# A change to a kernel

A Trainium2 kernel in raw Bass. Each change is traced through the code before it is run; then its result is given, and at the end why.

## The inputs

From the reference program:

~~~python
D_MODEL = 1024
BATCH = 1
SEQ = 256
DEPTH = 2
CHUNK = 64
Q_BLOCK = 128
A_HEADS = 8
A_HEAD_DIM = 64
IDX_HEADS = 4
IDX_DIM = 64
TOPK_MAX = 256
B_HEADS = 4
B_HEAD_DIM = 64
C_HEADS = 8
C_HEAD_DIM = 64
REL_BUCKETS = 32
REL_MAX_DIST = 128
D_FF = 2816
N_EXPERTS = 8
TOP_K_EXPERTS = 2
D_FF_EXPERT = 3584
EPS = 1e-6
SUBLN_EPS = 1e-5
A_WIDTH = A_HEADS * A_HEAD_DIM
B_WIDTH = B_HEADS * 2 * B_HEAD_DIM
C_WIDTH = C_HEADS * C_HEAD_DIM
BRANCH_WIDTHS = (A_WIDTH, B_WIDTH, C_WIDTH)
MIX_WIDTH = A_WIDTH + B_WIDTH + C_WIDTH
N_BRANCHES = 3
IN_SIZES = (A_WIDTH, A_WIDTH, A_WIDTH,
            IDX_HEADS * IDX_DIM, IDX_DIM, IDX_HEADS,
            B_WIDTH, B_WIDTH, B_WIDTH,
            C_WIDTH, C_WIDTH, C_WIDTH,
            N_BRANCHES * D_MODEL)
IN_WIDTH = sum(IN_SIZES)
N_DENSE = (DEPTH + 1) // 2
N_MOE = DEPTH // 2
kernel_name = "hybrid_dsa_diff_stickbreak_moe_block"
_drawn_inputs = setup_inputs
def setup_inputs(seed: int = 0) -> dict:
    key = jax.random.key(seed)
    ks = jax.random.split(key, 24)
    nrm = jax.random.normal
    f32 = jnp.float32
    w_br = jnp.concatenate(
        [nrm(ks[7 + j], (DEPTH, w, D_MODEL), f32) * w ** -0.5 for j, w in enumerate(BRANCH_WIDTHS)],
        axis=1)
    return {
        "x": nrm(ks[0], (BATCH, SEQ, D_MODEL), f32),
        "c": nrm(ks[1], (BATCH, D_MODEL), f32),
        "w_ada": nrm(ks[2], (DEPTH, D_MODEL, 6 * D_MODEL), f32) * 0.5 * D_MODEL ** -0.5,
        "b_ada": nrm(ks[3], (DEPTH, 6 * D_MODEL), f32) * 0.02,
        "norm1_g": 1.0 + 0.02 * nrm(ks[4], (DEPTH, D_MODEL), f32),
        "norm2_g": 1.0 + 0.02 * nrm(ks[5], (DEPTH, D_MODEL), f32),
        "w_in": nrm(ks[6], (DEPTH, D_MODEL, IN_WIDTH), f32) * D_MODEL ** -0.5,
        "w_br": w_br,
        "w_out": nrm(ks[10], (DEPTH, D_MODEL, D_MODEL), f32) * D_MODEL ** -0.5,
        "rel_bias": nrm(ks[11], (REL_BUCKETS, A_HEADS + B_HEADS), f32) * 0.5,
        "lam_params": nrm(ks[12], (DEPTH, 4, B_HEAD_DIM), f32) * 0.1,
        "subln_g": 1.0 + 0.02 * nrm(ks[13], (DEPTH, 2 * B_HEAD_DIM), f32),
        "ffn_w1": nrm(ks[14], (N_DENSE, D_MODEL, D_FF), f32) * D_MODEL ** -0.5,
        "ffn_w3": nrm(ks[15], (N_DENSE, D_MODEL, D_FF), f32) * D_MODEL ** -0.5,
        "ffn_w2": nrm(ks[16], (N_DENSE, D_FF, D_MODEL), f32) * D_FF ** -0.5,
        "router_w": nrm(ks[17], (N_MOE, D_MODEL, N_EXPERTS), f32) * D_MODEL ** -0.5,
        "router_b": nrm(ks[18], (N_MOE, N_EXPERTS), f32) * 0.01,
        "moe_w1": nrm(ks[19], (N_MOE, N_EXPERTS, D_MODEL, D_FF_EXPERT), f32) * D_MODEL ** -0.5,
        "moe_w3": nrm(ks[20], (N_MOE, N_EXPERTS, D_MODEL, D_FF_EXPERT), f32) * D_MODEL ** -0.5,
        "moe_w2": nrm(ks[21], (N_MOE, N_EXPERTS, D_FF_EXPERT, D_MODEL), f32) * D_FF_EXPERT ** -0.5,
        "final_g": 1.0 + 0.02 * nrm(ks[22], (D_MODEL,), f32),
    }
def setup_inputs(seed=0):
    import zlib
    import numpy as np
    out = dict(_drawn_inputs(seed))
    spreads = {}
    factors = {'norm1_g': 4.492,
     'norm2_g': 2.927,
     'lam_params': 3.734,
     'subln_g': 7.828,
     'router_b': 23.502,
     'final_g': 7.994}
    for name, (base, spread) in spreads.items():
        noise = np.random.default_rng([zlib.crc32(name.encode()), seed]).standard_normal(out[name].shape)
        drawn = base * np.exp(spread * noise) if base else spread * noise
        out[name] = __import__('jax').numpy.asarray(drawn.astype(out[name].dtype))
    for name, factor in factors.items():
        out[name] = (out[name] * factor).astype(out[name].dtype)
    return out
~~~

## The kernel

This version passes the check below. Parts that the changes do not touch are left out, as marked.

~~~python
import math
from contextlib import ExitStack
import numpy as np
import concourse.bass as bass
from concourse import mybir
F32 = mybir.dt.float32
F32R = mybir.dt.float32r
I32 = mybir.dt.int32
U32 = mybir.dt.uint32
ACT = mybir.ActivationFunctionType
ALU = mybir.AluOpType
AX_X = mybir.AxisListType.X
P = 128
D = 1024
S = 256
NT = S // P
KD = D // P
L = 2
# ... lines 19 to 25 left out
BUCKETS, MAX_DIST = 32, 128
F_DENSE, F_MOE, EXPERTS = 2816, 3584, 8
FB = 256
NF_DENSE, NF_MOE = F_DENSE // FB, F_MOE // FB
MAX_JOBS = EXPERTS + (2 * S) // (P + 1)
# ... lines 31 to 39 left out
def bucket_runs():
    half, exact = BUCKETS // 2, BUCKETS // 4
# ... lines 42 to 44 left out
    large = exact + (np.log(nf / np.float32(exact)) / np.float32(math.log(MAX_DIST / exact))
                     * np.float32(half - exact)).astype(np.int32)
    b = np.where(rel > 0, half, 0) + np.where(n < exact, n, np.minimum(large, half - 1))
    cuts = [0] + [i for i in range(1, len(b)) if b[i] != b[i - 1]] + [len(b)]
# ... lines 49 to 61 stand in the diff
def plan():
    g, s, at_g, at_s, order = 0, 0, {}, {}, []
    def put(key):
        nonlocal g, s
        at_g[key] = g
        g += 1
        if key[0] != "ada":
            at_s[key] = s
            s += 1
        order.append(key)
    base = {}
    for m in range(ADA_FIRST):
        for half in range(2):
            put(("ada", m, half))
    for l in range(L):
# ... lines 77 to 85 stand in the diff
        if l == 0:
            g, s = g + 3 * NF_DENSE, s + 3 * NF_DENSE
    return at_g, at_s, base, order
AT_G, AT_S, FFN_BASE, ORDER = plan()
KEY_AT = {g: key for key, g in AT_G.items()}
JOB_SIXES = 3 * NF_MOE // 6
# ... lines 92 to 107 left out
def rest(*_):
# ... lines 109 to 115 left out
def bank_plan():
    ready, free, first = [], [], {}
    signals = 0
    def put(key, name, counts, last_ht=None):
        nonlocal signals
        first[key] = len(free)
        for i, n in enumerate(counts):
            free.append((name, n))
            if last_ht is not None and i == len(counts) - 1:
                ready.append(("split_used", AT_S[last_ht] + 1))
            else:
                signals += 1
                ready.append(("proj_ready", signals))
# ... lines 129 to 147 left out
assert sum(n for _, n in SLOTS) == 38
# ... lines 149 to 163 left out
def build(nc, x, c, w_ada, b_ada, norm1_g, norm2_g, w_in, w_br, w_out, rel_bias, lam_params, subln_g, ffn_w1,
          ffn_w3, ffn_w2, router_w, router_b, moe_w1, moe_w3, moe_w2, final_g, out, rel_rows, rel_skew):
    with ExitStack() as ctx:
        def sb(name, shape, dt=F32):
            return ctx.enter_context(nc.sbuf_tensor(name, shape, dt))
        def sem(name):
            return ctx.enter_context(nc.semaphore(name))
# ... lines 171 to 180 left out
        vv = sb("vv", [P, 2, NT, 512])
# ... lines 182 to 187 left out
        gate = sb("gate", [P, NT, 512])
        gate_flat = gate[:, :, :].rearrange("p t n -> p (t n)")
        grow = sb("grow", [P, D])
# ... lines 191 to 195 left out
        before = sb("before", [P, P])
        ramp = sb("ramp", [P, P])
# ... lines 198 to 207 left out
        def vec(n):
            cut[0] += n
            assert cut[0] <= 512
            return small[:, cut[0] - n:cut[0]]
# ... lines 212 to 214 left out
        ssq, msq, rs, rt = vec(NT), vec(NT), vec(NT), vec(NT)
        mx, nmx, sums, rec = vec(8), vec(8), vec(8), vec(8)
        b_ssq, b_msq, b_rs, b_rt = vec(NT), vec(NT), vec(NT), vec(NT)
# ... lines 218 to 224 stand in the diff
        over, over_no, over_sel, junk8 = (vec(8) for _ in range(4))
        w12 = vec(4)
        job_pos = vec((MAX_JOBS + 1) * NT).rearrange("p (j t) -> p j t", t=NT)
# ... lines 228 to 234 stand in the diff
        def lo_slot(i):
# ... lines 236 to 241 stand in the diff
        one_hot_w = flat[:, 1280:1536].rearrange("p (t n) -> p t n", t=2)
        spread = flat[:, 1536:1792].rearrange("p (t n) -> p t n", t=2)
        qk_flat = qk[:, :, :, :, :].rearrange("p a b c n -> p (a b c n)")
        lam_rows = qk_flat[:, 0:512].rearrange("p (l v n) -> p l v n", l=L, v=4)
# ... lines 246 to 252 stand in the diff
        cur_ready = sem("cur_ready")
        ada_used = sem("ada_used")
        hi_ready = sem("hi_ready")
        lo_ready = sem("lo_ready")
# ... lines 257 to 262 stand in the diff
        bias_ready = sem("bias_ready")
        consts = sem("consts")
# ... lines 265 to 273 left out
        ada_done = sem("ada_done")
        proj_ready = sem("proj_ready")
        act_emptied = sem("act_emptied")
        x_added = sem("x_added")
# ... lines 278 to 293 left out
        av_ready = sem("av_ready")
        b_ssq_ready, b_msq_ready, b_rs_raw, ob_ready, ob_t = (sem(n) for n in (
            "b_ssq_ready", "b_msq_ready", "b_rs_raw", "ob_ready", "ob_t"))
        o_hi_ready, o_lo_ready = sem("o_hi_ready"), sem("o_lo_ready")
# ... lines 298 to 304 left out
        router_ps = sem("router_ps")
        router_e = sem("router_e")
        router_d = sem("router_d")
        sel_ready = sem("sel_ready")
        pos_ps = sem("pos_ps")
        jobs_ready = sem("jobs_ready")
# ... lines 311 to 338 left out
        def _(sp):
            def load(key):
# ... lines 341 to 343 left out
                if before_it is None and g >= RAW:
                    sp.wait_ge(lo_ready, FFN_BASE[0][1] + g - RAW - FFN_BASE[0][0] + 1)
                elif before_it is not None and before_it[0] == "ada":
                    sp.wait_ge(ada_used, 2 * before_it[1] + before_it[2] + 1)
                elif before_it is not None:
                    sp.wait_ge(lo_ready, AT_S[before_it] + 1)
                dst = raw[:, slot].rearrange("p (k n) -> p k n", k=4)
                src = source(key).rearrange("(k p) n -> p k n", p=P)
                for h in range(2):
                    sp.dma_start(dst[:, 2 * h:2 * h + 2], src[:, 2 * h:2 * h + 2]).then_inc(raw_in[slot], 16)
            def feed_forward(g0, s0, w1, w3, w2, nf, sixes=0):
                w2_blocks = w2.rearrange("(f k p) n -> f p k n", k=2, p=P)
                def room(n, more):
                    sp.wait_ge(lo_ready, count_of(nth(s0 + n, sixes + more)) - RAW + 1)
                def w13(n, f, half, more=0):
                    room(n, more)
                    slot = (g0 + n) % RAW
                    dst = raw[:, slot].rearrange("p (k w n) -> p k w n", k=4, w=2)
                    for w, wt in enumerate((w1, w3)):
                        src = wt[half * 512:half * 512 + 512, bass.ts(f, FB)].rearrange("(k p) n -> p k n", p=P)
                        sp.dma_start(dst[:, :, w], src).then_inc(raw_in[slot], 16)
                def w2_part(n, f, more=0):
                    room(n, more)
                    slot = (g0 + n) % RAW
                    dst = raw[:, slot].rearrange("p (k n) -> p k n", k=2)
                    for k in range(2):
                        sp.dma_start(dst[:, k], w2_blocks[f, :, k]).then_inc(raw_in[slot], 16)
                for half in range(2):
                    w13(half, 0, half)
                def step(f):
                    for half in range(2):
                        w13(3 * f[0] - 1 + half, number(f), half, f[1])
                    w2_part(3 * f[0] + 1, number(less(f, 1)), f[1])
                step(blk(1))
                pairs = (nf - 2) // 2
                with sp.Fori(0, pairs) as i:
                    step(blk(2, i))
                    step(blk(3, i))
                for n in range(2 + 2 * pairs, nf):
                    step(blk(n))
                w2_part(3 * nf - 1, nf - 1)
            sp.dma_start(c_rows, c.rearrange("b (k p) -> (b k) p", p=P)).then_inc(c_in, 16)
            for l in range(L):
                r = 64 * l
                sp.dma_start(vec_rows[r:r + 48, :], b_ada[l].rearrange("(k p) -> k p", p=P)).then_inc(vec_in, 16)
                sp.dma_start(vec_rows[r + 48:r + 56, :], norm1_g[l].rearrange("(k p) -> k p", p=P)).then_inc(vec_in, 16)
                sp.dma_start(vec_rows[r + 56:r + 64, :], norm2_g[l].rearrange("(k p) -> k p", p=P)).then_inc(vec_in, 16)
            sp.dma_start(xs[:, :, :], x[0].rearrange("(t p) d -> p t d", p=P)).then_inc(x_in, 16)
            for key in ORDER:
# ... lines 393 to 407 stand in the diff
        @block.gpsimd
        def _(pool):
            pool.dma_start(tab[:, :], rel_bias.rearrange("b h -> h b"), allow_slow_non_contiguous=True).then_inc(tab_in, 16)
            pool.dma_start(qk_flat[:, 0:512], lam_params.rearrange("l v n -> (l v n)").partition_broadcast(P)).then_inc(lam_in, 16)
            pool.dma_start(sub_flat, subln_g.rearrange("l n -> (l n)").partition_broadcast(P)).then_inc(sub_in, 16)
            pool.dma_start(grow[:, :], b_ada[0, 2 * D:3 * D].partition_broadcast(P)).then_inc(grow_in, 16)
            pool.dma_start(rw[:, :, :], router_w[0].rearrange("(k p) e -> p k e", p=P)).then_inc(rw_in, 16)
            pool.dma_start(rb, router_b[0].partition_broadcast(P)).then_inc(rb_in, 16)
# ... lines 416 to 427 left out
            for a, z, b in runs:
                pool.tensor_scalar(rel_row[:, a:z], cmask[0:HEADS + BHEADS, 0:z - a], tab[:, b:b + 1], None,
                                   ALU.add).then_inc(rel_made, 1)
            pool.wait_ge(rel_made, len(runs))
            pool.affine_select(out=cmask[:, :], in_=cmask[:, :], compare_op=ALU.is_gt, fill=NEG, base=P,
                               pattern=[[-1, S]], channel_multiplier=1).then_inc(consts, 1)
# ... lines 434 to 436 left out
            pool.dma_start(bass.AP(tensor=rel_skew.tensor, offset=0, ap=[[width + 1, P], [1, width]]),
                           bass.AP(tensor=rel_rows.tensor, offset=0, ap=[[0, P], [1, width]])).then_inc(rel_skewed, 16)
            pool.wait_ge(rel_skewed, 16)
            pool.dma_start(bias[:, :, :], bass.AP(tensor=rel_skew.tensor, offset=P - 1,
                                                  ap=[[width, P], [REL, HEADS + BHEADS], [1, S]])).then_inc(bias_in, 16)
            pool.wait_ge(bias_ready, 1)
            for l in range(L):
                pool.wait_ge(mask_ready, 2 * (l + 1))
                for h in range(HEADS):
                    if h >= 2:
                        pool.wait_ge(logits_used, 20 * l + 4 + h - 1)
# ... lines 448 to 458 stand in the diff
            steps = [0]
            def link(ins):
                steps[0] += 1
                ins.then_inc(act_step, 1)
                act.wait_ge(act_step, steps[0])
# ... lines 464 to 470 left out
            def norm(n):
                if n:
                    act.wait_ge(x_added, 4 * n)
# ... lines 474 to 480 left out
            def h_split(n):
                for kp in range(4):
                    act.wait_ge(h_ready, 4 * n + kp + 1)
                    act.activation(act_hi[:, 2 * kp:2 * kp + 2], h_tmp[:, kp % 2].rearrange("p (k n) -> p k n", k=2),
                                   ACT.Copy).then_inc(h_hi, 1)
            def empty(l, n):
                for j in range(2):
                    r = FIRST_R[("in", l, n)] + j
                    bank = ps[r % 3]
                    pair = bank[:, :].rearrange("p (k n) -> p k n", k=2)
                    written(act, r)
                    if n >= 10:
                        if n > 10:
                            act.wait_ge(merged, 12 * l + 2 * (n - 11) + j + 1)
                        act.activation(gate[:, j], bank[:, :], ACT.Sigmoid).then_inc(act_emptied, 1)
                    elif n == 3 and j == 0:
                        act.activation(qi[:, :, :], pair, ACT.Copy).then_inc(act_emptied, 1)
                    elif n == 3:
                        act.activation(ki[0:64, :], bank[0:64, 0:S], ACT.Copy)
                        act.activation(wi_t[64:128, :], bank[64:128, 0:S], ACT.Copy)
                        act.activation(ki[64:128, :], bank[64:128, S:2 * S], ACT.Copy).then_inc(act_emptied, 1)
                    else:
                        mixer = (n > 3) + (n > 6)
                        part = n - (0, 4, 7)[mixer]
                        if part == 2:
                            act.activation(vv[:, mixer % 2, j, :], bank[:, :], ACT.Copy).then_inc(act_emptied, 1)
# ... lines 507 to 529 left out
            def copy_pt(l, u):
# ... lines 531 to 534 left out
                if tn >= 2:
                    act.wait_ge(av_ready, tn - 1)
# ... lines 537 to 565 left out
            def feed_forward(T, g0, s0, nf, sixes=0, loops=0, between=(), done=None):
# ... lines 567 to 607 left out
            for l in range(L):
                hts = mixer_hts(l)
# ... lines 610 to 641 left out
                if l == 0:
                    h_split(1)
                    feed_forward(NT, *FFN_BASE[0], NF_DENSE)
                    split(mixer_hts(1)[0])
# ... lines 646 to 653 stand in the diff
                    ins = act.activation(gath[:, k], ps[6 + b][:, P * (k % 4):P * (k % 4) + P], ACT.Identity,
                                         bias=mods[:, 1, 2, k:k + 1], scale=mul_col[:, k:k + 1])
                ins.then_inc(gath_ready, 1)
# ... lines 657 to 660 left out
            def do_job(job, done=None):
                act.wait_ge(split_used, count_of(nth(FFN_BASE[1][1] - 2, JOB_SIXES * job)))
# ... lines 663 to 665 left out
                feed_forward(1, *FFN_BASE[1], NF_MOE, JOB_SIXES * job, job,
                             between=(rest, rest, rest, rest, lambda: copy_spread(job), rest,
                                      lambda: gathered(job + 1, 0), lambda: gathered(job + 1, 1)), done=done)
# ... lines 669 to 674 stand in the diff
            norm(4)
        @block.vector
        def _(dve):
            steps = [0]
            def link(ins):
                steps[0] += 1
                ins.then_inc(dve_step, 1)
                dve.wait_ge(dve_step, steps[0])
            def split_lo(g, s, ring=LO):
# ... lines 684 to 686 left out
                dve.tensor_tensor(lo_slot(slot_of(s, ring)), raw[:, slot_of(g, RAW)], hi[:, slot_of(s, HI)].bitcast(F32),
                                  ALU.subtract).then_inc(lo_ready, 1)
            def split(key):
                split_lo(nth(AT_G[key]), nth(AT_S[key]))
            stored = [0]
            def ada_store(m):
                stored[0] = m + 1
# ... lines 694 to 701 stand in the diff
                    dve.tensor_tensor(mods[:, l, v, 4 * (n % 2):4 * (n % 2) + 4], ps[MISC][:, 0:4],
                                      vec_cols[:, 64 * l + 4 * n:64 * l + 4 * n + 4], ALU.add).then_inc(ada_done, 1)
            def ada(m, half):
                g = AT_G[("ada", m, half)]
                if half == 0 and stored[0] < m:
                    ada_store(m - 1)
                dve.wait_ge(raw_in[g % RAW], 32 * (g // RAW + 1))
                wt = raw[:, g % RAW].rearrange("p (k n) -> p k n", k=4)
                for k in range(4):
                    col = c_col[:, 4 * half + k:4 * half + k + 1]
                    if half == 0 and k == 0:
                        ins = dve.tensor_scalar(ada_acc[:, :], wt[:, k], col, None, ALU.mult)
                    else:
                        ins = dve.scalar_tensor_tensor(ada_acc[:, :], wt[:, k], col, ada_acc[:, :], ALU.mult, ALU.add)
                    if k < 3:
                        link(ins)
                ins.then_inc(ada_used, 1)
                dve.wait_ge(ada_used, 2 * m + half + 1)
# ... lines 720 to 724 left out
            def norm(n, l=0, which=0):
                dve.wait_ge(ssq_ready, 2 * n + 2)
                dve.tensor_scalar(msq, ssq, 1.0 / D, EPS, ALU.mult, ALU.add).then_inc(msq_ready, 1)
# ... lines 728 to 734 left out
                col = 64 * l + 48 + 8 * which
                link(dve.scalar_tensor_tensor(mul_col, mods[:, l, 2 * which + 1], 1.0, vec_cols[:, col:col + 8],
                                              ALU.add, ALU.mult))
# ... lines 738 to 743 stand in the diff
                                      act_hi[:, 2 * kp:2 * kp + 2].bitcast(F32), ALU.subtract).then_inc(h_lo, 1)
                for kp in range(4):
                    r = FIRST_R[("norm", l, which)] + kp
# ... lines 747 to 757 stand in the diff
                        low(kp - 1)
                if split_it:
                    low(3)
            def topk(l, t):
# ... lines 762 to 767 left out
                dve.tensor_scalar(amask[:, P * t:P * t + n], sc, 0.5 * TAKEN, NEG, ALU.is_gt, ALU.mult).then_inc(mask_ready, 1)
# ... lines 769 to 800 left out
            def softmax_first(l, u):
                kind, h = UNITS[u]
                bank = ps[4 + u % 2]
                dve.wait_ge(logits_ready, NU * l + u + 1)
                buffer_free(l, u)
                if kind == "c":
                    z = work[:, 3 * (h % 2)]
                    dve.scalar_tensor_tensor(z[:, 0:P], bank[:, 0:P], SCALE, cmask[:, P:S], ALU.mult, ALU.add)
                    dve.scalar_tensor_tensor(z[:, P:UNIT], bank[:, P:UNIT], SCALE, cmask[:, :], ALU.mult,
                                             ALU.add).then_inc(z_ready, 1)
                    return
                buf, q = work[:, u % 4], 2 * (u % 4)
                if kind == "a":
                    dve.wait_ge(biasm_ready, 2 * (HEADS * l + h) + 2)
                    dve.scalar_tensor_tensor(buf, bank[:, 0:UNIT], SCALE, work[:, 4 + h % 2], ALU.mult,
                                             ALU.add).then_inc(logits_used, 1)
                else:
                    head_bias = bias[:, HEADS + h // 2]
                    dve.scalar_tensor_tensor(buf[:, 0:P], bank[:, 0:P], SCALE, head_bias[:, P:S], ALU.mult, ALU.add)
                    dve.scalar_tensor_tensor(buf[:, P:UNIT], bank[:, P:UNIT], SCALE, head_bias, ALU.mult,
                                             ALU.add).then_inc(logits_used, 1)
# ... lines 822 to 825 left out
            def softmax_second(l, u):
# ... lines 827 to 835 left out
                elif kind == "b" and h % 2:
# ... lines 837 to 841 left out
                    dve.scalar_tensor_tensor(first[:, P:UNIT], first[:, P:UNIT], rec[:, f + 1:f + 2], buf[:, P:UNIT],
                                             ALU.mult, ALU.add).then_inc(p_ready, 1)
                elif kind == "c":
                    z, sp, run = (work[:, 3 * (h % 2) + i] for i in range(3))
# ... lines 846 to 853 left out
                    dve.tensor_tensor(z, z, run, ALU.subtract).then_inc(d_ready, 1)
            def diff_norm(l, u):
# ... lines 856 to 860 left out
                dve.tensor_scalar(b_msq, b_ssq, 1.0 / (2 * HD), SUB_EPS, ALU.mult, ALU.add).then_inc(b_msq_ready, 1)
# ... lines 862 to 867 left out
            def empty_o(l, u):
# ... lines 869 to 873 left out
                dve.tensor_tensor(o_lo[:, slot, ch], ps[OB][:, 0:S],
                                  o_hi[:, slot, ch].bitcast(F32), ALU.subtract).then_inc(o_lo_ready, 1)
            def merge(l, u):
                n = u % 2
                for t in range(NT):
                    r = FIRST_R[("br", l, u)] + t
                    written(dve, r)
                    dst = xn[:, t, 512 * n:512 * n + 512]
                    if u < 2:
                        ins = dve.tensor_tensor(dst, ps[r % 3][:, :], gate[:, t], ALU.mult)
                    else:
                        link(dve.tensor_tensor(gate[:, t], ps[r % 3][:, :], gate[:, t], ALU.mult))
                        ins = dve.tensor_tensor(dst, dst, gate[:, t], ALU.add)
# ... lines 887 to 899 stand in the diff
                    split_lo(nth(g0 + n, sixes + more), nth(s0 + n, sixes + more), LO if T == 2 else JOB_LO)
                def product(f):
                    for t in range(T):
                        b = t if T == 2 else f[0] % 2
                        dve.wait_ge(silu_ready, block_count(T, f, t, loops))
                        dve.tensor_tensor(prod[:, b], ps[b][:, FB:2 * FB], silu[:, b], ALU.mult).then_inc(prod_ready, 1)
                def copy_lo(f):
                    dve.wait_ge(gt_hi, block_no(T, f, loops))
                    dve.tensor_tensor(o_lo[:, f[0] % 2, 0:2, 0:T * P], ps[2][:, 0:T * FB].rearrange("p (b n) -> p b n", b=2),
                                      o_hi[:, f[0] % 2, 0:2, 0:T * P].bitcast(F32), ALU.subtract).then_inc(gt_lo, 1)
                def step(f):
                    part(3 * f[0], f[1])
                    part(3 * f[0] + 1, f[1])
                    copy_lo(less(f, 1))
                    part(3 * f[0] + 2, f[1])
                    product(f)
                part(0)
                part(1)
                part(2)
                product(blk(0))
                for f in range(1, max(2, len(between))):
                    if between:
                        between[f - 1]()
                    step(blk(f))
                if between:
                    between[-1]()
                start = max(2, len(between))
                pairs = (nf - start) // 2
                with dve.Fori(0, pairs) as i:
                    step(blk(start, i))
                    step(blk(start + 1, i))
# ... lines 931 to 964 stand in the diff
                    link(dve.scalar_tensor_tensor(over_sel, over_no, float(k + 1), over, ALU.is_equal, ALU.mult))
                    for src, dst in ([(pos2[:, t], job_pos[:, j, t:t + 1]) for t in range(NT)]
                                     + [(comb2[:, t], job_comb[:, j, t:t + 1]) for t in range(NT)]
                                     + [(ramp[:, 0:EXPERTS], job_exp_f[:, j:j + 1])]):
                        link(dve.tensor_tensor(junk8, over_sel, src, ALU.mult))
                        link(dve.reduce_sum(dst, junk8, AX_X))
                link(dve.tensor_scalar(job_pos[:, EXPERTS:MAX_JOBS, :], job_pos[:, EXPERTS:MAX_JOBS, :], -float(P), None, ALU.add))
                link(dve.tensor_scalar(job_exp_f[:, MAX_JOBS:MAX_JOBS + 1], over_no[:, EXPERTS - 1:EXPERTS], float(EXPERTS - 1),
                                       None, ALU.add))
                dve.tensor_copy(job_i[0:1, :], job_exp_f[0:1, 0:MAX_JOBS + 1]).then_inc(jobs_ready, 1)
                dve.wait_ge(jobs_ready, 1)
            dve.wait_ge(vec_t, 1)
            dve.tensor_copy(vec_cols[:, :], ps[MISC][:, 0:P])
            dve.tensor_copy(c_col, ps[MISC][:, P:P + KD]).then_inc(vec_done, 1)
# ... lines 979 to 995 left out
            for l in range(L):
                hts = mixer_hts(l)
                dve.wait_ge(ada_done, (ADA_FIRST, 20)[l])
                norm(2 * l, l, 0)
                h_make(l, 0)
                if l == 0:
                    split(hts[0])
                    dve.wait_ge(bias_in, 16)
                    dve.memset(bias[0:64, :, S - CHUNK:S], NEG).then_inc(bias_ready, 1)
# ... lines 1005 to 1030 left out
                            empty_o(l, back3)
                for kp in range(4):
                    r = FIRST_R[("mt", l)] + kp
# ... lines 1034 to 1043 stand in the diff
                    if hts[y][3] == 1:
# ... lines 1045 to 1073 stand in the diff
                dve.wait_ge(cur_ready, job + 1)
                for t in range(NT):
                    dve.tensor_scalar(one_hot[:, t], ramp[:, :], cur_pos[:, t:t + 1], None, ALU.is_equal)
# ... lines 1077 to 1079 left out
            def one_hots_next(job):
                dve.wait_ge(spread_ps, job + 1)
                one_hots(job + 1)
            def add_up(job, t, n):
                dve.wait_ge(acc_done, 4 * job + (2 * t + n + 1))
                dve.wait_ge(scat_ps, 4 * job + (2 * t + n + 1))
                dst = moe_acc[:, t, 512 * n:512 * n + 512]
                dve.tensor_tensor(dst, dst, ps[6 + n][:, :], ALU.add).then_inc(acc_done, 1)
            def do_job(job, done=None):
                for b in range(2):
                    dve.wait_ge(gath_hi, 2 * job + (b + 1))
                    dve.tensor_tensor(job_lo[:, 4 * b:4 * b + 4], gath[:, 4 * b:4 * b + 4],
                                      job_hi[:, 4 * b:4 * b + 4].bitcast(F32), ALU.subtract).then_inc(gath_lo, 1)
# ... lines 1093 to 1102 stand in the diff
                for n in range(2):
                    add_up(last_job, t, n)
# ... lines 1105 to 1111 stand in the diff
                ins = dve.scalar_tensor_tensor(xs[:, t], xs[:, t], rs[:, t:t + 1], fin_g, ALU.mult, ALU.mult)
            ins.then_inc(out_ready, 1)
        @block.tensor
        def _(pe):
# ... lines 1116 to 1126 left out
            def ada_sum(m):
                l, n = ADA[m]
                pe.wait_ge(ada_used, 2 * m + 2)
                if m:
                    pe.wait_ge(ada_done, m)
                if n in (4, 5, 10, 11):
                    ins = pe.matmul(ps[MISC][:, :], ones[:, :], ada_acc[:, :], start=True, stop=True)
                else:
                    for j in range(4):
                        ins = pe.matmul(ps[MISC][:, j:j + 1], ada_acc[:, P * j:P * j + P], ones[:, 0:1], start=True, stop=True)
                ins.then_inc(ada_ps, 1)
# ... lines 1138 to 1150 left out
                    router(3)
            def router(kp):
                pe.wait_ge(h_ready, 12 + kp + 1)
# ... lines 1154 to 1160 stand in the diff
                s = AT_S[key]
                w_hi, w_lo = (w.rearrange("p (k n) -> p k n", k=4) for w in weights(nth(s)))
                kind, _, n, m = key
                first_r = FIRST_R[("br", l, 2 * n + m) if kind == "br" else (kind, l, n)]
                opens, closes = kind == "br" or m == 0, kind == "br" or m == 1
                if kind == "in" and n in (0, 1, 3, 4, 5, 7, 8):
                    starts = (0, 128, 256, 192) if n == 3 else (0, 128, 256, 384)
                    for b in range(4):
# ... lines 1169 to 1171 left out
                        dst = ps[r % 3][:, S * (b % 2):S * (b % 2) + S]
# ... lines 1173 to 1259 left out
            def feed_forward(T, s0, nf, sixes=0, loops=0, between=()):
# ... lines 1261 to 1318 left out
            pe.wait_ge(vec_in, 16 * 3 * L)
            pe.wait_ge(c_in, 16)
            pe.transpose(ps[MISC][:, 0:P], vec_rows, ident[:, :])
            pe.transpose(ps[MISC][:, P:P + KD], c_rows, ident[0:KD, 0:KD]).then_inc(vec_t, 1)
# ... lines 1323 to 1326 left out
            for l in range(L):
                hts = mixer_hts(l)
# ... lines 1329 to 1333 left out
                for i, (_, n) in enumerate(SLOTS):
# ... lines 1335 to 1346 left out
                    for k in range(n):
# ... lines 1348 to 1351 left out
                        if hts[y][0] == "br":
                            pe.wait_ge(o_hi_ready, 12 * l + 4 * hts[y][2] + 4)
                            pe.wait_ge(o_lo_ready, 12 * l + 4 * hts[y][2] + 4)
# ... lines 1355 to 1373 left out
                pe.wait_ge(xn_ready, 4 * l + 4)
                if l == 1:
# ... lines 1376 to 1383 stand in the diff
            pe.wait_ge(sel_ready, 2)
            for col, terms in ((16, [(before, 0)]), (24, [(ones, 0), (before, 1)]), (32, [(ones, 0), (ones, 1)])):
                for i, (mat, t) in enumerate(terms):
# ... lines 1387 to 1397 stand in the diff
                    pe.wait_ge(acc_done, 4 * two_before + (4 + b))
                for k in range(4 * b, 4 * b + 4):
# ... lines 1400 to 1415 left out
            def do_job(job, done=None):
# ... lines 1417 to 1425 left out
                feed_forward(1, FFN_BASE[1][1], NF_MOE, JOB_SIXES * job, job, between=(
                    lambda: scatters((0, 0), (0, 1)), rest, lambda: scatters((1, 0)), last_scatter, rest,
                    lambda: gather(job + 1, 0, done), lambda: gather(job + 1, 1, done), rest))
# ... lines 1429 to 1434 stand in the diff
                for n in range(2):
                    scatter(last_job, t, n)
# ... lines 1437 to 1456 left out
~~~

## The check

Each version is built for the chip and then run in the instruction-level simulator with its race detector on. The run must end, and the outputs must be finite and agree with the reference within bounds. A version can fail by a data race, a semaphore race, a deadlock, NaN or inf, wrong values, a read of memory that it has not written, or a refusal by the build. The simulator fills memory that was never written with NaN and refuses most reads of bytes that still belong to an earlier tile.

## Change 1, to the kernel above

~~~diff
--- before.py
+++ after.py
@@ -49,13 +49,15 @@
     return [(a, z, int(b[a])) for a, z in zip(cuts, cuts[1:])]
 ADA = ([(0, n) for n in range(10)] + [(1, n) for n in (0, 1, 2, 3, 6, 7, 8, 9)]
        + [(0, 10), (0, 11), (1, 4), (1, 5), (1, 10), (1, 11)])
-ADA_FIRST, ADA_G2 = 4, {0: (18, 20), 1: (22, 24)}
+ADA_FIRST, ADA_STORED = 4, {0: 20, 1: 24}
 def mixer_hts(l):
     hts = [("in", l, n, half) for n in range(10) for half in range(2)]
     for u in range(6):
         hts += [("in", l, 10 + u, 0), ("in", l, 10 + u, 1), ("br", l, u // 2, u % 2)]
     return hts + [("out", l, n, half) for n in range(2) for half in range(2)]
 def ada_after(l, y):
+    if 30 <= y < 34:
+        return [(ADA_STORED[l] - 2 + (y - 30) // 2, y % 2)]
     if l == 0:
         return [(ADA_FIRST + y // 2, y % 2)] if y < 28 else []
     return [(20 + y // 2, y % 2)] if y < 4 else []
@@ -77,9 +79,6 @@
         for y, ht in enumerate(mixer_hts(l)):
             put(ht)
             for m, half in ada_after(l, y):
-                put(("ada", m, half))
-        for m in range(*ADA_G2[l]):
-            for half in range(2):
                 put(("ada", m, half))
         base[l] = (g, s)
         order.append(("ffn", l))
@@ -218,7 +217,8 @@
         max8 = vec(8)
         neg_lam = vec(L)
         lam_e = vec(4)
-        rb, logit, top8, idx_f, one1, one2 = (vec(8) for _ in range(6))
+        rb = vec(8)
+        logit, top8, idx_f, one1, one2 = ([vec(8) for _ in range(NT)] for _ in range(5))
         sel2 = vec(2 * 8).rearrange("p (t e) -> p t e", t=NT)
         comb2 = vec(2 * 8).rearrange("p (t e) -> p t e", t=NT)
         pos2 = vec(2 * 8).rearrange("p (t e) -> p t e", t=NT)
@@ -228,7 +228,7 @@
         job_comb = vec((MAX_JOBS + 1) * NT).rearrange("p (j t) -> p j t", t=NT)
         job_exp_f = vec(MAX_JOBS + 1)
         cur_pos, cur_comb = vec(NT), vec(NT)
-        idx_u = sb("idx_u", [P, 8], U32)
+        idx_u = sb("idx_u", [P, 8 * NT], U32)
         job_i = sb("job_i", [1, MAX_JOBS + 1], I32)
         rw = sb("rw", [P, KD, EXPERTS])
         job_hi, job_lo = act_hi[:, :, 0:P], act_hi[:, :, P:2 * P]
@@ -236,6 +236,7 @@
             return lo[:, i] if i < LO else act_lo[:, :, :].rearrange("p k n -> p (k n)")
         flat = work[:, :, :].rearrange("p a n -> p (a n)")
         h_tmp = flat[:, 0:1024].rearrange("p (b n) -> p b n", b=2)
+        h_router = flat[:, 0:2048].rearrange("p (b n) -> p b n", b=4)
         silu = flat[:, 0:512].rearrange("p (t n) -> p t n", t=2)
         prod = flat[:, 512:1024].rearrange("p (t n) -> p t n", t=2)
         one_hot = flat[:, 1024:1280].rearrange("p (t n) -> p t n", t=2)
@@ -246,7 +247,7 @@
         moe_acc = qk_flat[:, 0:2048].rearrange("p (t n) -> p t n", t=NT)
         y_sb = qk_flat[:, 2048:3072]
         gath = qk_flat[:, 3072:4096].rearrange("p (k n) -> p k n", k=KD)
-        fin_g = vv[:, 0].rearrange("p t n -> p (t n)")
+        fin_g, g2_row = (vv[:, i].rearrange("p t n -> p (t n)") for i in range(2))
         ps = [ctx.enter_context(nc.psum_tensor(f"ps{i}", [P, 512], F32)) for i in range(8)]
         MISC, TP, OB = 3, 6, 7
         raw_in = [sem(f"raw_in{i}") for i in range(RAW)]
@@ -257,6 +258,7 @@
         split_used = sem("split_used")
         x_in, vec_in, c_in, lam_in, sub_in, tab_in, rw_in, rb_in, fg_in, out_done = (
             sem(n) for n in ("x_in", "vec_in", "c_in", "lam_in", "sub_in", "tab_in", "rw_in", "rb_in", "fg_in", "out_done"))
+        g2_in = sem("g2_in")
         grow_in = sem("grow_in")
         rel_made = sem("rel_made")
         rel_out, rel_skewed, bias_in = sem("rel_out"), sem("rel_skewed"), sem("bias_in")
@@ -393,15 +395,16 @@
                 if key[0] != "ffn":
                     load(key)
                 else:
-                    sp.wait_ge(ada_used, 2 * ADA_G2[key[1]][1])
+                    sp.wait_ge(ada_used, 2 * ADA_STORED[key[1]])
                     if key[1] == 0:
                         feed_forward(*FFN_BASE[0], ffn_w1[0], ffn_w3[0], ffn_w2[0], NF_DENSE)
             sp.wait_ge(lo_ready, FFN_BASE[1][1])
+            feed_forward(*FFN_BASE[1], moe_w1[0, 0], moe_w3[0, 0], moe_w2[0, 0], NF_MOE)
             sp.wait_ge(jobs_ready, 1)
             last_job = sp.value_load(job_i[0:1, MAX_JOBS:MAX_JOBS + 1], min_val=EXPERTS - 1, max_val=MAX_JOBS - 1)
-            with sp.Fori(0, last_job + 1) as job:
-                e = sp.value_load(job_i[0:1, bass.ds(job, 1)], min_val=0, max_val=EXPERTS - 1)
-                feed_forward(*FFN_BASE[1], moe_w1[0, e], moe_w3[0, e], moe_w2[0, e], NF_MOE, JOB_SIXES * job)
+            with sp.Fori(0, last_job) as done:
+                e = sp.value_load(job_i[0:1, bass.ds(done + 1, 1)], min_val=0, max_val=EXPERTS - 1)
+                feed_forward(*FFN_BASE[1], moe_w1[0, e], moe_w3[0, e], moe_w2[0, e], NF_MOE, JOB_SIXES * (done + 1))
             sp.wait_ge(out_ready, 1)
             sp.dma_start(out[0].rearrange("(t p) d -> p t d", p=P), xs[:, :, :]).then_inc(out_done, 16)
             sp.wait_ge(out_done, 16)
@@ -448,11 +451,12 @@
                     buf = work[:, 4 + h % 2]
                     pool.tensor_tensor(buf[:, 0:P], bias[:, h, P:S], amask[:, 0:P], ALU.add).then_inc(biasm_ready, 1)
                     pool.tensor_tensor(buf[:, P:UNIT], bias[:, h, :], amask[:, P:UNIT], ALU.add).then_inc(biasm_ready, 1)
-                pool.wait_ge(x_added, 8 * l + 4)
-                pool.dma_start(grow[:, :], b_ada[l, 5 * D:6 * D].partition_broadcast(P)).then_inc(grow_in, 16)
+                pool.wait_ge(av_ready, 20 * l + 12)
+                pool.dma_start(g2_row, b_ada[l, 5 * D:6 * D].partition_broadcast(P)).then_inc(g2_in, 16)
                 if l == 0:
-                    pool.wait_ge(x_added, 8)
+                    pool.wait_ge(x_added, 4)
                     pool.dma_start(grow[:, :], b_ada[1, 2 * D:3 * D].partition_broadcast(P)).then_inc(grow_in, 16)
+            pool.wait_ge(x_added, 8 * (L - 1) + 4)
             pool.dma_start(fin_g, final_g.partition_broadcast(P)).then_inc(fg_in, 16)
         @block.scalar
         def _(act):
@@ -646,8 +650,6 @@
             for t in range(NT):
                 act.wait_ge(router_d, t + 1)
                 act.activation(w12[:, t:t + 1], w12[:, 2 + t:3 + t], ACT.Exp).then_inc(router_e, 1)
-            act.wait_ge(jobs_ready, 1)
-            last_job = act.value_load(job_i[0:1, MAX_JOBS:MAX_JOBS + 1], min_val=EXPERTS - 1, max_val=MAX_JOBS - 1)
             def gathered(job, b):
                 act.wait_ge(gath_ps, 2 * job + (b + 1))
                 for k in range(4 * b, 4 * b + 4):
@@ -669,6 +671,8 @@
             for b in range(2):
                 gathered(0, b)
             do_job(0)
+            act.wait_ge(jobs_ready, 1)
+            last_job = act.value_load(job_i[0:1, MAX_JOBS:MAX_JOBS + 1], min_val=EXPERTS - 1, max_val=MAX_JOBS - 1)
             with act.Fori(0, last_job) as done:
                 do_job(done + 1, done)
             copy_y(last_job)
@@ -694,8 +698,8 @@
                 l, n = ADA[m]
                 dve.wait_ge(ada_ps, m + 1)
                 if n in (4, 5, 10, 11):
-                    dve.wait_ge(grow_in, 16 * (1 + 2 * l + (n > 5)))
-                    dst = grow[:, 512 * (n % 2):512 * (n % 2) + 512]
+                    dve.wait_ge(g2_in if n > 5 else grow_in, 16 * (l + 1))
+                    dst = (g2_row if n > 5 else grow)[:, 512 * (n % 2):512 * (n % 2) + 512]
                     dve.tensor_tensor(dst, ps[MISC][:, :], dst, ALU.add).then_inc(ada_done, 1)
                 else:
                     v = {0: 0, 1: 1, 3: 2, 4: 3}[n // 2]
@@ -738,6 +742,7 @@
             def h_make(l, which):
                 n = 2 * l + which
                 split_it = (l, which) != (1, 1)
+                tmp = h_tmp if split_it else h_router
                 def low(kp):
                     dve.wait_ge(h_hi, 4 * n + kp + 1)
                     dve.tensor_tensor(act_lo[:, 2 * kp:2 * kp + 2], h_tmp[:, kp % 2].rearrange("p (k n) -> p k n", k=2),
@@ -747,11 +752,9 @@
                     written(dve, r)
                     if split_it and kp >= 2:
                         dve.wait_ge(h_lo, 4 * n + kp - 1)
-                    if not split_it and kp >= 2:
-                        dve.wait_ge(router_ps, kp - 1)
                     for j in range(2):
                         k = 2 * kp + j
-                        ins = dve.tensor_scalar(h_tmp[:, kp % 2, j * S:j * S + S], ps[r % 3][:, j * S:j * S + S],
+                        ins = dve.tensor_scalar(tmp[:, kp % (2 if split_it else 4), j * S:j * S + S], ps[r % 3][:, j * S:j * S + S],
                                                 mul_col[:, k:k + 1], mods[:, l, 2 * which, k:k + 1], ALU.mult, ALU.add)
                     ins.then_inc(h_ready, 1)
                     if split_it and kp:
@@ -887,13 +890,13 @@
                     ins.then_inc(merged, 1)
                 dve.wait_ge(merged, 12 * l + 2 * u + 2)
             quarters, product_read = [0], [0, 0]
-            def residual(bank, t, n):
+            def residual(bank, t, n, g_row):
                 dst = xs[:, t, 512 * n:512 * n + 512]
                 if product_read[t]:
                     dve.wait_ge(x_added, product_read[t])
                 quarters[0] += 1
                 product_read[t] = quarters[0]
-                link(dve.tensor_tensor(gate[:, t], bank, grow[:, 512 * n:512 * n + 512], ALU.mult))
+                link(dve.tensor_tensor(gate[:, t], bank, g_row[:, 512 * n:512 * n + 512], ALU.mult))
                 dve.tensor_tensor(dst, dst, gate[:, t], ALU.add).then_inc(x_added, 1)
             def feed_forward(T, g0, s0, nf, sixes=0, loops=0, between=()):
                 def part(n, more=0):
@@ -931,34 +934,40 @@
                 for n in range(start + 2 * pairs, nf):
                     step(blk(n))
                 copy_lo(blk(nf - 1))
-            def route(t):
-                link(dve.tensor_tensor(logit, ps[MISC][:, 8 * t:8 * t + 8], rb, ALU.add))
-                link(dve.max(top8, logit))
-                link(dve.max_index(idx_u[:, :], top8, logit))
-                link(dve.tensor_copy(idx_f, idx_u[:, :]))
-                dve.tensor_scalar(one1, ramp[:, 0:8], idx_f[:, 0:1], None, ALU.is_equal)
-                link(dve.tensor_scalar(one2, ramp[:, 0:8], idx_f[:, 1:2], None, ALU.is_equal))
-                dve.tensor_tensor(sel2[:, t], one1, one2, ALU.add).then_inc(sel_ready, 1)
-                dve.tensor_tensor(w12[:, 2 + t:3 + t], top8[:, 1:2], top8[:, 0:1], ALU.subtract).then_inc(router_d, 1)
-                dve.wait_ge(router_e, t + 1)
-                link(dve.tensor_scalar(idx_f[:, 0:1], w12[:, t:t + 1], 1.0, None, ALU.add))
-                link(dve.reciprocal(idx_f[:, 1:2], idx_f[:, 0:1]))
-                link(dve.tensor_tensor(idx_f[:, 2:3], w12[:, t:t + 1], idx_f[:, 1:2], ALU.mult))
-                link(dve.tensor_scalar(one1, one1, idx_f[:, 1:2], None, ALU.mult))
-                link(dve.scalar_tensor_tensor(comb2[:, t], one2, idx_f[:, 2:3], one1, ALU.mult, ALU.add))
-            def make_jobs():
+            def route():
+                tiles = range(NT)
+                def both(make):
+                    make(0)
+                    link(make(1))
+                both(lambda t: dve.tensor_tensor(logit[t], ps[MISC][:, 8 * t:8 * t + 8], rb, ALU.add))
+                both(lambda t: dve.max(top8[t], logit[t]))
+                both(lambda t: dve.max_index(idx_u[:, 8 * t:8 * t + 8], top8[t], logit[t]))
+                both(lambda t: dve.tensor_copy(idx_f[t], idx_u[:, 8 * t:8 * t + 8]))
+                both(lambda t: dve.tensor_scalar(one1[t], ramp[:, 0:8], idx_f[t][:, 0:1], None, ALU.is_equal))
+                both(lambda t: dve.tensor_scalar(one2[t], ramp[:, 0:8], idx_f[t][:, 1:2], None, ALU.is_equal))
+                for t in tiles:
+                    dve.tensor_tensor(sel2[:, t], one1[t], one2[t], ALU.add).then_inc(sel_ready, 1)
+                for t in tiles:
+                    dve.tensor_tensor(w12[:, 2 + t:3 + t], top8[t][:, 1:2], top8[t][:, 0:1], ALU.subtract).then_inc(router_d, 1)
+                dve.wait_ge(router_e, NT)
+                both(lambda t: dve.tensor_scalar(idx_f[t][:, 0:1], w12[:, t:t + 1], 1.0, None, ALU.add))
+                both(lambda t: dve.reciprocal(idx_f[t][:, 1:2], idx_f[t][:, 0:1]))
+                both(lambda t: dve.tensor_tensor(idx_f[t][:, 2:3], w12[:, t:t + 1], idx_f[t][:, 1:2], ALU.mult))
+                both(lambda t: dve.tensor_scalar(one1[t], one1[t], idx_f[t][:, 1:2], None, ALU.mult))
+                both(lambda t: dve.scalar_tensor_tensor(comb2[:, t], one2[t], idx_f[t][:, 2:3], one1[t], ALU.mult, ALU.add))
                 dve.wait_ge(pos_ps, 1)
-                for t in range(NT):
-                    at = pos2[:, t]
-                    link(dve.scalar_tensor_tensor(at, ps[MISC][:, 16 + 8 * t:24 + 8 * t], 1.0, sel2[:, t], ALU.add, ALU.mult))
-                    link(dve.tensor_scalar(at, at, -1.0, None, ALU.add))
-                link(dve.tensor_scalar(over, ps[MISC][:, 32:40], float(P), None, ALU.is_gt))
+                both(lambda t: dve.scalar_tensor_tensor(pos2[:, t], ps[MISC][:, 16 + 8 * t:24 + 8 * t], 1.0, sel2[:, t],
+                                                        ALU.add, ALU.mult))
+                both(lambda t: dve.tensor_scalar(pos2[:, t], pos2[:, t], -1.0, None, ALU.add))
+                dve.tensor_scalar(over, ps[MISC][:, 32:40], float(P), None, ALU.is_gt)
+                for t in tiles:
+                    dve.tensor_copy(job_pos[:, 0:EXPERTS, t], pos2[:, t])
+                    ins = dve.tensor_copy(job_comb[:, 0:EXPERTS, t], comb2[:, t])
+                link(ins)
+            def more_jobs():
                 link(dve.tensor_tensor_scan(over_no, over, over, 0.0, ALU.add, ALU.max))
                 dve.memset(job_pos[:, MAX_JOBS], -1.0)
                 dve.memset(job_comb[:, MAX_JOBS], 0.0)
-                for t in range(NT):
-                    dve.tensor_copy(job_pos[:, 0:EXPERTS, t], pos2[:, t])
-                    dve.tensor_copy(job_comb[:, 0:EXPERTS, t], comb2[:, t])
                 dve.tensor_copy(job_exp_f[:, 0:EXPERTS], ramp[:, 0:EXPERTS])
                 for k in range(MAX_JOBS - EXPERTS):
                     j = EXPERTS + k
@@ -1034,10 +1043,8 @@
                     dve.wait_ge(m_hi, 4 * l + kp + 1)
                     dve.tensor_tensor(act_lo[:, 2 * kp:2 * kp + 2], ps[r % 3][:, :].rearrange("p (k n) -> p k n", k=2),
                                       act_hi[:, 2 * kp:2 * kp + 2].bitcast(F32), ALU.subtract).then_inc(m_lo, 1)
-                g2 = ADA_G2[l]
-                if stored[0] < g2[0]:
-                    ada_store(g2[0] - 1)
-                dve.wait_ge(ada_done, g2[0])
+                ada_store(ADA_STORED[l] - 1)
+                dve.wait_ge(ada_done, ADA_STORED[l])
                 for y in range(38, 42):
                     if y < 41:
                         split(hts[y + 1])
@@ -1045,29 +1052,21 @@
                         for t in range(NT):
                             r = FIRST_R[("out", l, hts[y][2])] + t
                             written(dve, r)
-                            residual(ps[r % 3][:, :], t, hts[y][2])
+                            residual(ps[r % 3][:, :], t, hts[y][2], grow)
                 norm(2 * l + 1, l, 1)
                 h_make(l, 1)
                 if l == 1:
                     dve.wait_ge(router_ps, 4)
                     dve.wait_ge(rb_in, 16)
-                    for t in range(NT):
-                        route(t)
-                    make_jobs()
-                for m in range(*g2):
-                    for half in range(2):
-                        ada(m, half)
-                ada_store(g2[1] - 1)
-                dve.wait_ge(ada_done, g2[1])
+                    route()
                 if l == 0:
                     feed_forward(NT, *FFN_BASE[0], NF_DENSE)
                     dve.wait_ge(split_used, FFN_BASE[0][1] + 3 * NF_DENSE)
                     for t in range(NT):
                         for n in range(2):
-                            residual(ps[4 + 2 * t + n][:, :], t, n)
+                            residual(ps[4 + 2 * t + n][:, :], t, n, g2_row)
                     split(mixer_hts(1)[0])
             dve.memset(moe_acc, 0.0).then_inc(acc_done, 1)
-            last_job = dve.value_load(job_i[0:1, MAX_JOBS:MAX_JOBS + 1], min_val=EXPERTS - 1, max_val=MAX_JOBS - 1)
             def one_hots(job):
                 dve.tensor_copy(cur_pos, job_pos[:, bass.ds(job, 1), :].rearrange("p j t -> p (j t)"))
                 dve.tensor_copy(cur_comb, job_comb[:, bass.ds(job, 1), :].rearrange("p j t -> p (j t)")).then_inc(cur_ready, 1)
@@ -1093,10 +1092,11 @@
                 add = rest if done is None else lambda t, n: add_up(done, t, n)
                 feed_forward(1, *FFN_BASE[1], NF_MOE, JOB_SIXES * job, job, between=(
                     rest, lambda: add(0, 0), lambda: add(0, 1), lambda: add(1, 0), lambda: add(1, 1),
-                    lambda: one_hots_next(job), rest, rest))
+                    lambda: one_hots_next(job), rest, more_jobs if done is None else rest))
             one_hots(0)
             dve.wait_ge(split_used, FFN_BASE[1][1])
             do_job(0)
+            last_job = dve.value_load(job_i[0:1, MAX_JOBS:MAX_JOBS + 1], min_val=EXPERTS - 1, max_val=MAX_JOBS - 1)
             with dve.Fori(0, last_job) as done:
                 do_job(done + 1, done)
             for t in range(NT):
@@ -1105,7 +1105,7 @@
             dve.wait_ge(acc_done, 4 * last_job + 5)
             for t in range(NT):
                 for n in range(2):
-                    residual(moe_acc[:, t, 512 * n:512 * n + 512], t, n)
+                    residual(moe_acc[:, t, 512 * n:512 * n + 512], t, n, g2_row)
             norm(4)
             dve.wait_ge(fg_in, 16)
             for t in range(NT):
@@ -1154,7 +1154,7 @@
                 for j in range(2):
                     k = 2 * kp + j
                     for t in range(NT):
-                        ins = pe.matmul(ps[MISC][:, 8 * t:8 * t + 8], h_tmp[:, kp % 2, j * S + t * P:j * S + t * P + P],
+                        ins = pe.matmul(ps[MISC][:, 8 * t:8 * t + 8], h_router[:, kp, j * S + t * P:j * S + t * P + P],
                                         rw[:, k], start=(k == 0 and t == 0), stop=(k == KD - 1), skip_group_check=True)
                 ins.then_inc(router_ps, 1)
             def mixer_ht(l, key):
@@ -1376,8 +1376,6 @@
                     pe.wait_ge(rw_in, 16)
                 transpose_x(("norm", l, 1), 2 * l + 1)
                 if l == 0:
-                    for m in range(*ADA_G2[0]):
-                        ada_sum(m)
                     pe.wait_ge(h_hi, 8)
                     pe.wait_ge(h_lo, 8)
                     feed_forward(NT, FFN_BASE[0][1], NF_DENSE)
@@ -1387,11 +1385,6 @@
                     ins = pe.matmul(ps[MISC][:, col:col + 8], mat[:, :], sel2[:, t], start=(i == 0), stop=(i == len(terms) - 1),
                                     skip_group_check=True)
             ins.then_inc(pos_ps, 1)
-            pe.wait_ge(jobs_ready, 1)
-            for m in range(*ADA_G2[1]):
-                ada_sum(m)
-            pe.wait_ge(ada_done, len(ADA))
-            last_job = pe.value_load(job_i[0:1, MAX_JOBS:MAX_JOBS + 1], min_val=EXPERTS - 1, max_val=MAX_JOBS - 1)
             def gather(job, b, two_before=None):
                 pe.wait_ge(hot_ready, job + 1)
                 if two_before is not None:
@@ -1429,6 +1422,8 @@
             for b in range(2):
                 gather(0, b)
             do_job(0)
+            pe.wait_ge(jobs_ready, 1)
+            last_job = pe.value_load(job_i[0:1, MAX_JOBS:MAX_JOBS + 1], min_val=EXPERTS - 1, max_val=MAX_JOBS - 1)
             with pe.Fori(0, last_job) as done:
                 do_job(done + 1, done)
             for t in range(NT):
~~~

### Trace

1. Hunks in order.
- `ADA_STORED` replaces `ADA_G2`; `ada_after` gives adas at y 30..33; `plan` drops the tail adas.
- `logit, top8, idx_f, one1, one2` get one copy per tile; `idx_u` becomes 16 wide.
- `h_router` is a four-buffer view of `flat[0:2048]`; `g2_row` is `vv[:, 1]`; `g2_in` is new.
- SP: ffn waits on `2 * ADA_STORED`; job 0 is loaded with static expert 0 before `jobs_ready`.
- Pool: new waits and a DMA into `g2_row`.
- ACT and PE: the `jobs_ready` wait and load move behind `do_job(0)`.
- DVE: `ada_store` target, `h_make` waits, `residual` row, `route`, `more_jobs` inside job 0.
- PE: router operand; tail `ada_sum` calls and the `ada_done` wait removed.

2. Ada numbering. `ADA` has indices 0..9 for layer 0, 10..17 for layer 1, 18,19 = (0,10),(0,11), 20,21 = (1,4),(1,5), 22,23 = (1,10),(1,11). Layer 0: y 0..27 gives 4..17; y 30,31 gives 18 and y 32,33 gives 19. Layer 1: y 0..3 gives 20,21; y 30..33 gives 22,23. The order stays monotone, each m has both halves, and the total stays 24, so the values in `FFN_BASE` do not move. The calls inside the slot loops stand in omitted lines; y 30..33 lies in their range of 38.

3. Raw slots at the ffn. `room` waits for `s0 + n - RAW + 1`, which ignores adas in the window. Can a slot be refilled too early? The last ada is at y=33; keys y 34..41 follow with no ada. An occupant among those has s exactly `s0+n-RAW`, so the count is exact. An older occupant precedes ada 19 half 1 on DVE, and `sp.wait_ge(ada_used, 40)` covers it. Layer 1 additionally waits for all of `lo_ready`. Exact in both cases.

4. MISC bank with adas at y 30..33. Does another user own it then? In the old code ada 17 (y=27), and ada 21 in layer 1 (y=3), had their `ps[MISC]` result read by `ada_store(g2[0] - 1)` after the mt copies. The bank therefore lay untouched through that period. Now `ada(18,0)` stores 17, `ada(19,0)` stores 18 and the explicit call stores 19; PE `ada_sum(m)` waits for `ada_done >= m`, satisfied each time. In layer 1 `ada(22,0)` stores 21, then 22, 23. Finals are 20 and 24, matching the waits.

5. `g2_row` in `vv[:, 1]`. V of mixer b is written there by ACT (`mixer % 2`) and read by the av matmuls. Pool waits for `av_ready >= 20*l + 12`. The branch waits `12*l + 4*n + 4` on `o_hi_ready` put outputs in order a, b, c; eight a units plus four b results make 12, and c's eight make 20. So all b reads are finished; c uses `vv[:, 0]`. Is the row overwritten before use? In layer 1 ACT writes `vv[:, 1]` at n=6, after its `norm(2)` waits `x_added >= 8`. The eighth increment follows the last layer 0 `residual` read of `g2_row`. The second DMA waits for av 32, after those writes and reads. The final residual reads layer 1's row, and `fin_g` uses the other half after `x_added >= 12`.

6. Could DVE hang on `g2_in`? `ada_store(18)` runs at y=32 and waits for 16. PE's `ada_sum(18)` follows y 31, and y=28 is a branch b half needing `o_hi_ready >= 8`, hence av 12. Pool has no later obstacle before that DMA: its bias loop is complete with branch a. For `grow`, pool waits for `x_added >= 4`, so layer 0's grow reads are done; ada 20,21 wait for `grow_in >= 32`, and exactly two grow DMAs exist. No cycle.

7. Router buffers. `tmp[:, kp % 4]` for kp 0..3 gives columns 0, 512, 1024, 1536, each 512 wide; work entries reach index 5. With UNIT spanning P plus S, 384, six entries are 2304 columns, above 2048. No buffer is rewritten in this pass, so the removed `router_ps` waits have no job left. PE reads `h_router[:, kp]` after `h_ready >= 12+kp+1`. The upper half overlaps `one_hot`, `one_hot_w` and `spread`: `one_hots(0)` comes after DVE's `router_ps >= 4`, and ACT's `copy_spread` follows a PE product made from those one-hots. Earlier attention uses of work are behind the branch, mt and out products. The `split_it` path still uses two buffers with its `h_lo` wait.

8. `route`. Each `both` issues t=0, t=1 and waits on the second; DVE is strict FIFO per the Trainium skill's VectorE/PSUM text. That text also warns same-engine read-after-write needs a semaphore. Is any dependent pair left without one? one1 and one2 writes each have links before `sel2`; sel2 is read for pos2 many links later; pos2 and comb2 are linked before copying to `job_pos` and `job_comb`. `over` is followed by the linked copies. Logits leave MISC before `sel_ready`, and PE writes columns 16..39 only at 2. `router_d` reaches 2 and ACT returns `router_e` 2. Each instruction takes one PSUM tensor at most.

9. PE lost `jobs_ready` before job 0. Could it overwrite pos counts in MISC early? `gather(0, b)` starts with `hot_ready >= 1`, made after `one_hots(0)`, which follows the linked copies, hence the pos and over reads. No later `ada_sum` exists.

10. `more_jobs`. `between` has 8 entries; f=1..7 calls 0..6, then `between[-1]()` calls `more_jobs` once, outside both Fori loops, so static `steps[0]` counts stay right. `one_hots_next(0)` at entry 5 reads job 1, already copied; `more_jobs` writes j from 8 up. MAX_JOBS = 8 + 512//129 = 11. Job 8's read occurs in job 7, long after. `over`, `pos2` and `comb2` keep their values. `jobs_ready` reaches 1 before every value_load: DVE in program order plus its own wait, the others by wait.

11. Does SP hold back something DVE needs for block 7? All 42 loads of job 0 are issued before SP's `jobs_ready`, and `room` waits only for earlier splits. No cycle. The static expert equals old `job_exp_f[0] = ramp[0]` = 0. The dynamic loop covers jobs 1..last; `done + 1` is at most 10 inside 12 entries, and `JOB_SIXES * (done + 1)` matches the other engines.

12. Space. `vec` grows by 40 columns. The printed allocations sum to about 298; omitted lines hold the rest of 512, so the total cannot be formed, but 214 columns remain for them. `idx_u` adds 32 bytes per partition. One more semaphore is small.

13. Weighing: the riskiest new access is the `g2_row` DMA over V of mixer b. `av_ready >= 20*l + 12` closes the read side, and ACT's `x_added >= 8` closes the next layer's overwrite. The remaining doubts are omitted slot-loop lines and the exact `vec` total. The forecast is a pass.

Verdict before the run: it passes the check (chance of passing: 83 in 100).

### Result

The version passed the check.

## Why change 1 passed

A near version failed with a data race:

~~~text
RaceCondition: Single-core race (core 0)
READ(vv) without proper synchronization with prior op WRITE(vv) that updates fg_in to 16, but this READ only waited on fg_in >= 0. The prior op is SDMA packets on SWDGE queue 0 (qPoolDynamic) engines 0,1,2,3,4,5,6,7,8,9,10,11,12,13,14,15 (#12 on engine 0).
Prior Instruction I-951 :  PL DMACopy out=[dt.float32@vv_set:[[2048, 128], [1, 1024]]] in=[dt.float32@in_final_g_dram_set:[[0, 128], [1, 1024]]] queue=qPoolDynamic mode=Copy oob_is_err=True cce_op=AluOpType.bypass single_packet=False ant_dge_precooked=False  update:S[fg_in]+=16
[cut]
~~~

From that version to this one:

~~~diff
--- before.py
+++ after.py
@@ -457,4 +457,5 @@
                     pool.wait_ge(x_added, 4)
                     pool.dma_start(grow[:, :], b_ada[1, 2 * D:3 * D].partition_broadcast(P)).then_inc(grow_in, 16)
+            pool.wait_ge(x_added, 8 * (L - 1) + 4)
             pool.dma_start(fin_g, final_g.partition_broadcast(P)).then_inc(fg_in, 16)
         @block.scalar
~~~

The easiest place to break was `fin_g`, which is `vv[:, 0]`. Mixer c stores its V there (`mixer % 2` with mixer 2). The change replaces pool's `pool.wait_ge(x_added, 8 * l + 4)` with `pool.wait_ge(av_ready, 20 * l + 12)`. In layer 1 that is 32, enough for a and b but not for the eight c results still to come. The old wait had also held back the `fin_g` DMA behind it.

The added `pool.wait_ge(x_added, 8 * (L - 1) + 4)` asks for 12: 4 residual quarters from layer 0's output projection, 4 from its feed-forward, 4 from layer 1's output projection. Those last products depend on the whole attention of layer 1, so c's reads are finished.

The near version lacks only this line. Its message names the DMACopy that raises `fg_in` and writes 1024 of vv's 2048 columns from offset 0, which is `fin_g`, and a READ of vv that waited only on `fg_in >= 0`. The reader is not named; likely it is a tensor-engine read of c's V in layer 1.

The deciding rule comes from the message and the code: where another engine reads the old tenant, a DMA may overwrite a shared buffer only behind a wait that covers that tenant's last reader. `g2_row` needs only b's reads finished, so count 32 suffices there.

On a chip. No chip run of this version is shown, and a pass in the simulator leaves that open.

The trace in hindsight. The forecast was right. Step 5 decided it, but only in part: it gave `fin_g` the right wait, "after `x_added >= 12`", and noted that c uses `vv[:, 0]`. It never said that 32 leaves c's eight results open, and step 13 ranked the `g2_row` write as riskiest instead. The unit order and the `av_ready` increments behind step 5, the slot loops behind steps 4 and 6, and the column total of step 12 rest on left-out lines. The pass settles in the simulator the doubts about those slot loops, and the build settles the column total.

To carry over. When a wait in front of one DMA is weakened or moved, check each later DMA on that queue which relied on it, and compare the new count with the last reader of every half of a reused buffer.
